# A change to a kernel

A Trainium2 kernel in Tile. Each change is traced through the code before it is run; then its result is given, and at the end why.

## The inputs

From the reference program:

~~~python
D_MODEL = 1024
BATCH = 1
SEQ = 1024
DEPTH = 2
LRU_WIDTH = D_MODEL
LRU_BLOCKS = 8
LRU_BLOCK = LRU_WIDTH // LRU_BLOCKS
CONV_WIDTH = 4
LRU_C = 8.0
HEAD_DIM = 64
N_Q_HEADS = D_MODEL // HEAD_DIM
N_KV_HEADS = 2
GQA_GROUP = N_Q_HEADS // N_KV_HEADS
ATTN_WIDTH = N_Q_HEADS * HEAD_DIM
KV_WIDTH = N_KV_HEADS * HEAD_DIM
WINDOW = 128
REL_BUCKETS = 32
REL_MAX_DIST = 128
CHUNK = 128
GMLP_WIDTH = 2 * D_MODEL
GMLP_GROUPS = 8
GMLP_GROUP_DIM = GMLP_WIDTH // GMLP_GROUPS
EPS = 1e-6
N_EVEN = (DEPTH + 1) // 2
N_ODD = DEPTH // 2
IN_A_SPLITS = (LRU_WIDTH, LRU_WIDTH, ATTN_WIDTH, KV_WIDTH, KV_WIDTH, ATTN_WIDTH)
IN_A_WIDTH = sum(IN_A_SPLITS)
OUT_A_WIDTH = LRU_WIDTH + ATTN_WIDTH
IN_C_WIDTH = 3 * GMLP_WIDTH
kernel_name = "hybrid_rglru_swa_sink_chunked_gmlp"
~~~

The reference program's inputs, by name, type and shape:

~~~text
x: float32 [1, 1024, 1024]
norm_a: float32 [1, 1024]
w_in_a: float32 [1, 1024, 4352]
conv_w: float32 [1, 4, 1024]
conv_b: float32 [1, 1024]
gate_a_w: float32 [1, 8, 128, 128]
gate_a_b: float32 [1, 1024]
gate_x_w: float32 [1, 8, 128, 128]
gate_x_b: float32 [1, 1024]
lru_lambda: float32 [1, 1024]
q_norm_g: float32 [1, 64]
k_norm_g: float32 [1, 64]
sinks: float32 [1, 16]
w_out_a: float32 [1, 2048, 1024]
rel_bias: float32 [32, 16]
norm_c: float32 [1, 1024]
w_in_c: float32 [1, 1024, 6144]
ln_v_g: float32 [1, 2048]
ln_v_b: float32 [1, 2048]
spatial_w: float32 [1, 8, 128, 128]
spatial_b: float32 [1, 8, 128]
w_out_c: float32 [1, 2048, 1024]
~~~

## The kernel

This version passes the check below. Parts that the changes do not touch are left out, as marked.

~~~python
import math
from contextlib import ExitStack
import numpy as np
import concourse.bass as bass
import concourse.tile as tile
from concourse import mybir
from concourse.masks import make_identity
from concourse._compat import with_exitstack
F32 = mybir.dt.float32
F32R = mybir.dt.float32r
AF = mybir.ActivationFunctionType
ALU = mybir.AluOpType
AX = mybir.AxisListType
ET = mybir.EngineType
P = 128
S = 1024
D = 1024
NT = S // P
KT = D // P
HD = 64
NH = 16
NKV = 2
EPS = 1e-6
SPLIT_STEPS = {(c, b): i + 4 * c for c in range(3) for b, i in ((2, 7), (3, 8), (4, 9), (6, 10))}
SPLIT_STEPS.update({(3, 1): 19, (3, 2): 20, (3, 3): 21, (3, 6): 22})
NEG = -1.0e30
C_ZA, C_GA, C_Q, C_K, C_V, C_GB = 0, 1024, 2048, 3072, 3200, 3328
W_IN_A = 4352
GW = 2048
NDIST = 383
R_CONV_W, R_CONV_B, R_GAB, R_GXB, R_LAM, R_LNG, R_LNB = 0, 32, 40, 48, 56, 64, 80
N_ROWS = 96
def bc(ap, pos, n):
    dims = [list(d) for d in ap.ap]
    dims.insert(pos, [0, n])
    return bass.AP(tensor=ap.tensor, offset=ap.offset, ap=dims)
def flip(ap):
    dims = [list(d) for d in ap.ap]
    step, n = dims[-1]
    dims[-1] = [-step, n]
    return bass.AP(tensor=ap.tensor, offset=ap.offset + step * (n - 1), ap=dims)
def rows_bc(ap, n):
    return bass.AP(tensor=ap.tensor, offset=ap.offset, ap=[[0, P], [1, n]])
# ... lines 44 to 48 left out
):
# ... lines 50 to 53 left out
    const = ctx.enter_context(tc.tile_pool(name="const", bufs=1))
    big = ctx.enter_context(tc.tile_pool(name="big", bufs=16))
    wpool = ctx.enter_context(tc.tile_pool(name="wpool", bufs=5))
    rawpool = ctx.enter_context(tc.tile_pool(name="rawpool", bufs=2))
    ps = ctx.enter_context(tc.tile_pool(name="ps", bufs=8, space=bass.MemoryType.PSUM))
    dram = ctx.enter_context(tc.tile_pool(name="dram", bufs=1, space=bass.MemoryType.DRAM))
    def bank(name):
        return ps.tile([P, 512], F32, tag="p", name=name)
    def big_tile(dt, name):
        return big.tile([P, 2048], dt, tag="m", name=name)
    specs = []
    index = {}
    def add_spec(key, src):
        index[key] = len(specs)
        specs.append(src)
    def cols_k4(w, kh, c0):
        return w[kh * 512:(kh + 1) * 512, c0:c0 + 256].rearrange("(k p) c -> p k c", p=P)
    def cols_k8(w, c0):
        return w[:, c0:c0 + P].rearrange("(k p) c -> p k c", p=P)
    def cols_k2(w, r0, c0):
        return w[r0:r0 + 256, c0:c0 + 512].rearrange("(k p) c -> p k c", p=P)
# ... lines 75 to 90 left out
    def fetch_weights(i):
        for j in range(len(raws), min(i, last_spec[0]) + 1):
            raws[j] = rawpool.tile([P, specs[j].shape[1], specs[j].shape[2]], F32, tag="raw", name=f"raw{j}")
            nc.sync.dma_start(out=raws[j], in_=specs[j])
    def load_weights(i, prefetch=True):
        for j in range(len(wtiles), min(i, last_spec[0]) + 1):
            fetch_weights(j)
            hi = wpool.tile(list(raws[j].shape), F32R, tag="wh", name=f"wh{j}")
            lo = wpool.tile(list(raws[j].shape), F32R, tag="wl", name=f"wl{j}")
            nc.scalar.copy(out=hi, in_=raws[j])
            nc.vector.tensor_tensor(out=lo, in0=raws[j], in1=hi.bitcast(F32), op=ALU.subtract)
            wtiles.append((hi, lo))
            if prefetch:
                fetch_weights(j + 2)
    def weight(*key):
        i = index[key]
        load_weights(i + ahead[0])
        return wtiles[i]
    def mm3(acc, lh, ll, rh, rl, first, last, shared=False):
        nc.tensor.matmul(acc, lhsT=lh, rhs=rh, start=first, stop=False, skip_group_check=shared)
        nc.tensor.matmul(acc, lhsT=lh, rhs=rl, start=False, stop=False, skip_group_check=shared)
        nc.tensor.matmul(acc, lhsT=ll, rhs=rh, start=False, stop=last, skip_group_check=shared)
    ident = const.tile([P, P], F32, name="ident")
    make_identity(nc, ident)
    half_neg = const.tile([P, 8], F32, name="half_neg")
    nc.vector.memset(half_neg, -0.5)
    pair_ones = const.tile([P, 2], F32, name="pair_ones")
# ... lines 118 to 120 left out
    def power_rsqrt(dst, mean, width, name):
        m = small.tile([P, width], F32, tag="rsq", name=name)
        nc.vector.tensor_scalar(out=m, in0=mean[0], scalar1=mean[1], scalar2=EPS, op0=ALU.mult, op1=ALU.add)
        nc.gpsimd.tensor_tensor(out=dst, in0=m, in1=half_neg[:, :width], op=ALU.pow)
    small = ctx.enter_context(tc.tile_pool(name="small", bufs=4))
    def norm_square(xt, t, pool):
        xs = pool.tile([P, D], F32, tag="x4k", name=f"nxs{t}", bufs=3)
        ss = small.tile([P, 1], F32, tag="nss", name=f"nss{t}")
        nc.scalar.activation(out=xs, in_=xt, func=AF.Square, accum_out=ss)
        return xs, ss
    def norm_root(ss, t):
        rs = small.tile([P, 1], F32, tag="nrs", name=f"nrs{t}")
        power_rsqrt(rs, (ss, 1.0 / D), 1, f"nm{t}")
        return rs
    def norm_rs(xt, t, pool):
        xs, ss = norm_square(xt, t, pool)
        return xs, norm_root(ss, t)
    def norm_mul(xt, xs, rs, gain, parts=1):
        n = D // parts
        for i in range(parts):
            sl = slice(i * n, (i + 1) * n)
            nc.vector.scalar_tensor_tensor(out=xs[:, sl], in0=xt[:, sl], scalar=rs, in1=gain[:, sl],
                                           op0=ALU.mult, op1=ALU.mult)
    def h_tiles(tag):
        return [[[big_tile(F32R, f"{tag}{part}{i}{j}").rearrange("p (k s) -> p k s", k=4) for j in range(2)]
                 for i in range(2)] for part in "hl"]
    def h_at(hs, k, s0, n):
        return hs[k // 4][s0 // 512][:, k % 4, s0 % 512:s0 % 512 + n]
    def norm_transpose(xs, name, hh, hl, t):
        for i in range(2):
            pt = bank(f"pt{name}_{i}")
            for k in range(4):
                nc.tensor.transpose(pt[:, k * P:(k + 1) * P], xs[:, (4 * i + k) * P:(4 * i + k + 1) * P], ident)
            src = pt.rearrange("p (k s) -> p k s", k=4)
            c0 = (t % 4) * P
            dst_h = hh[i][t // 4][:, :, c0:c0 + P]
            dst_l = hl[i][t // 4][:, :, c0:c0 + P]
            nc.scalar.copy(out=dst_h, in_=src)
            nc.vector.tensor_tensor(out=dst_l, in0=src, in1=dst_h.bitcast(F32), op=ALU.subtract)
            yield src
    def proj_stationary_w(acc, key, hh, hl, s0, k0=0, k1=8):
        wh, wl = weight(*key)
        for k in range(k0, k1):
            mm3(acc, wh[:, k, :], wl[:, k, :], h_at(hh, k, s0, 512), h_at(hl, k, s0, 512),
                k == 0, k == 7)
    hh, hl = h_tiles("h")
    cols = const.tile([P, N_ROWS], F32, name="cols")
    sink_bc = const.tile([P, NH], F32, name="sink_bc")
    gk2 = const.tile([P, HD], F32, name="gk2")
    c_full = const.tile([P, 8], F32, name="c_full")
    c_half = const.tile([P, 8], F32, name="c_half")
    rdram = dram.tile([NH, 384], F32, name="rdram")
    x1dram = dram.tile([S, D], F32, name="x1dram")
    vdram = dram.tile([8, P, NT, 256], F32, name="vdram")
    ydram = dram.tile([8, P, 2, S], F32, name="ydram")
    p0 = ExitStack()
    pre = p0.enter_context(tc.tile_pool(name="pre", bufs=1, reuse_waits="tile"))
    xps = {}
    def load_x(t):
        if t % 2 == 0:
            xps[t // 2] = big_tile(F32, f"xp{t // 2}").rearrange("p (t c) -> p t c", t=2)
        xt = xps[t // 2][:, t % 2, :]
        nc.sync.dma_start(out=xt, in_=x[t * P:(t + 1) * P, :])
        return xt
    manual = tc.manual_schedule(engines={ET.Activation, ET.DVE, ET.Pool, ET.SP})
    manual.__enter__()
    xts = [load_x(0), load_x(1)]
    gain_a = pre.tile([P, D], F32, name="gain_a")
# ... lines 189 to 191 left out
    gq_bc = pre.tile([P, HD], F32, name="gq_bc")
    gk_bc = pre.tile([P, HD], F32, name="gk_bc")
# ... lines 194 to 199 left out
    kv_rows = pre.tile([P, NT, 256], F32, name="kv_rows")
    def kv_pass(t, w_part, h_part, first, last):
        if first:
            kst[t] = bank(f"pk{t}")
        hs = (hh, hl)[h_part]
        for kh in range(2):
            w = weight("kv", kh)[w_part]
            for k in range(4):
                kk = kh * 4 + k
                nc.tensor.matmul(kst[t][:, :256], lhsT=h_at(hs, kk, t * P, P), rhs=w[:, k, :],
                                 start=first and kk == 0, stop=last and kk == 7)
    def kv_raw(t):
        kraw = kv_rows[:, t, :]
        nc.scalar.copy(out=kraw, in_=kst[t][:, :256])
        sq = pre.tile([P, P], F32, tag="ksq", name=f"ksq{t}", bufs=2)
        nc.vector.tensor_tensor(out=sq, in0=kraw[:, :P], in1=kraw[:, :P], op=ALU.mult)
        ss = small.tile([P, 2], F32, tag="kss", name=f"kss{t}")
        nc.vector.tensor_reduce(out=ss, in_=sq.rearrange("p (h d) -> p h d", d=HD), axis=AX.X, op=ALU.add)
        rs = small.tile([P, 2], F32, tag="krs", name=f"krs{t}")
        power_rsqrt(rs, (ss, 1.0 / HD), 2, f"km{t}")
        kst[t] = kraw, rs
    def v_split():
        v = kv_rows[:, :, P:2 * P].rearrange("p b (h d) -> p b h d", d=HD)
        more = pre.tile([P, NT - 1, NKV, HD], F32, name="v_diff")
        nc.scalar.copy(out=v_all[:, :, :, 0, :], in_=v)
        nc.gpsimd.tensor_tensor(out=more, in0=v[:, :NT - 1], in1=v[:, 1:], op=ALU.subtract)
        nc.gpsimd.tensor_tensor(out=v_all[:, :, :, 1, :], in0=v, in1=v_all[:, :, :, 0, :].bitcast(F32), op=ALU.subtract)
        nc.scalar.copy(out=v_more[:, 1:, :, 0, :], in_=more)
        nc.gpsimd.tensor_tensor(out=v_more[:, 1:, :, 1, :], in0=more, in1=v_more[:, 1:, :, 0, :].bitcast(F32),
                                op=ALU.subtract)
    def k_norm(t):
        kraw, rs = kst[t]
        kn = pre.tile([P, 2, HD], F32, tag="kn", name=f"kn{t}", bufs=2)
        for h in range(2):
            nc.vector.scalar_tensor_tensor(out=kn[:, h, :], in0=kraw[:, h * HD:(h + 1) * HD],
                                           scalar=rs[:, h:h + 1], in1=gk2, op0=ALU.mult, op1=ALU.mult)
        ks_h = pre.tile([P, 2, 2, HD], F32R, tag="ks_h", name=f"ks_h{t}", bufs=2)
        ks_l = pre.tile([P, 2, 2, HD], F32R, tag="ks_l", name=f"ks_l{t}", bufs=2)
        nc.scalar.copy(out=ks_h, in_=bc(kn, 2, 2))
        nc.gpsimd.tensor_tensor(out=ks_l, in0=bc(kn, 2, 2), in1=ks_h.bitcast(F32), op=ALU.subtract)
        kst[t] = ks_h, ks_l
    def k_transpose(t, ks_h, ks_l):
        pt = bank(f"pkt{t}")
        for h in range(2):
            for r, ks in enumerate((ks_h, ks_l)):
                nc.tensor.transpose(pt[:, (2 * h + r) * P:(2 * h + r + 1) * P],
                                    ks[:, h].bitcast(F32).rearrange("p r d -> p (r d)"), ident)
        for h in range(2):
            nc.scalar.copy(out=kt[h][:, :, t * P:(t + 1) * P],
                           in_=pt[:, h * 256:(h + 1) * 256].rearrange("p (r s) -> p r s", r=2))
    def col(r0, n):
        return cols[:, r0 + n:r0 + n + 1]
    rel_ext = pre.tile([33, NH], F32, name="rel_ext")
    oh = pre.tile([33, NDIST + 1], F32, name="oh")
    rows = pre.tile([N_ROWS, P], F32, name="rows")
    nc.vector.memset(rel_ext, NEG)
    def load_consts():
        nc.sync.dma_start(out=sink_bc, in_=rows_bc(sinks[0], NH))
        nc.sync.dma_start(out=rel_ext[0:32, :], in_=rel_bias)
        nc.sync.dma_start(out=oh, in_=onehot)
        for r0, src in ((R_CONV_B, conv_b), (R_GAB, gate_a_b), (R_GXB, gate_x_b), (R_LAM, lru_lambda)):
            nc.sync.dma_start(out=rows[r0:r0 + 8, :], in_=src[0].rearrange("(k p) -> k p", p=P))
        for r0, src in ((R_LNG, ln_v_g), (R_LNB, ln_v_b)):
            nc.sync.dma_start(out=rows[r0:r0 + 16, :], in_=src[0].rearrange("(k p) -> k p", p=P))
        nc.sync.dma_start(out=rows[R_CONV_W:R_CONV_W + 32, :],
                          in_=conv_w[0].rearrange("w (k p) -> (w k) p", p=P))
    def tail_consts():
        pb = bank("pb")
        nc.tensor.matmul(pb[:NH, :NDIST + 1], lhsT=rel_ext, rhs=oh, start=True, stop=True)
        rsb = pre.tile([NH, NDIST + 1], F32, name="rsb")
        nc.vector.tensor_copy(out=rsb, in_=pb[:NH, :NDIST + 1])
        nc.sync.dma_start(out=rdram, in_=rsb)
        pr = bank("pr")
        nc.tensor.transpose(pr[:, :N_ROWS], rows, ident[:N_ROWS, :N_ROWS])
        nc.vector.tensor_copy(out=cols, in_=pr[:, :N_ROWS])
    gb_acc = {}
    yb = [None] * 4
    def gb_step(c, f, half, khalf):
        if yb[c] is None:
            yb[c] = big_tile(F32, f"yb{c}").rearrange("p (f s) -> p f s", f=2)
        if khalf == 0:
            gb_acc[0] = bank(f"gb{c}_{f}_{half}")
        acc = gb_acc[0]
        proj_stationary_w(acc, ("gb", 2 * c + f), hh, hl, half * 512, khalf * 4, khalf * 4 + 4)
        return (yb[c][:, f, half * 512:(half + 1) * 512], acc) if khalf == 1 else None
    def gb_silu(c):
        nc.scalar.activation(out=yb[c], in_=yb[c], func=AF.Silu)
    def gb_part(c, f, half):
        for kh in range(2):
            evac = gb_step(c, f, half, kh)
        nc.scalar.copy(out=evac[0], in_=evac[1])
    def decay_consts():
        lam = cols[:, R_LAM:R_LAM + 8]
        sp = [const.tile([P, 8], F32, name=f"sp{i}") for i in range(5)]
# ... lines 294 to 311 left out
    def norm_next(t):
        if t < NT:
            xsr[t] = norm_rs(xts[t], t, pre)
    def mul_next(t):
        if t < NT:
            norm_mul(xts[t], *xsr[t], gain_a, parts=2 if t < 2 else 1)
    def transpose_next(t):
        if t < NT:
            list(norm_transpose(xsr[t][0], t, hh, hl, t))
# ... lines 321 to 336 left out
    for t in range(NT):
# ... lines 338 to 341 left out
        else:
# ... lines 343 to 347 left out
            k_norm(t - 1)
            if t == 2 or t == 3:
                load_weights(t)
            kv_pass(t, 0, 1, False, True)
        if t == 3:
            tail_consts()
        if t == 3 or t == 4:
            gb_part(0, t - 3, 0)
        if t >= 2:
# ... lines 357 to 365 left out
    decay_consts()
    manual.__exit__(None, None, None)
    p0.close()
    p1 = ExitStack()
    at = p1.enter_context(tc.tile_pool(name="at", bufs=2, reuse_waits="tile"))
# ... lines 371 to 373 left out
    def bias_tile(hp):
        if hp not in bias_tiles:
            bt = at.tile([P, 2, 256], F32, tag="bias", name=f"bias{hp}")
            src = bass.AP(tensor=rdram.tensor, offset=rdram.offset + hp * 2 * 384,
                          ap=[[1, P], [384, 2], [1, 256]])
            nc.sync.dma_start(out=bt, in_=src)
            bias_tiles[hp] = bt
        return bias_tiles[hp]
    q_state = {}
    def q_step(hc, j):
        c, half = divmod(hc, 2)
        p, kh = divmod(j, 2)
        if kh == 0:
            q_state["acc"] = bank(f"pq{hc}_{p}")
        proj_stationary_w(q_state["acc"], ("q", c, p), hh, hl, half * 512, kh * 4, kh * 4 + 4)
        return kh == 1
    def q_parts(hc, p):
        acc = q_state["acc"]
        if p == 0:
            q_state[hc] = at.tile([P, 4, 4, P], F32R, tag="qs", name=f"qs{hc}"), []
        qs = q_state[hc][0]
        def block(p0):
            return flip(acc[p0:p0 + HD, :].rearrange("p (b s) -> p b s", b=4))
        sq = at.tile([P, 4, P], F32, tag="sq", name=f"sq{hc}_{p}", bufs=1)
# ... lines 398 to 404 left out
    def q_stats(hc, p, sq):
        acc = bank(f"st{hc}_{p}")
        for b in range(4):
            nc.tensor.matmul(acc[:, 2 * b:2 * b + 2], lhsT=sq[:, b, :], rhs=pair_ones, start=True, stop=True)
        m = small.tile([P, 8], F32, tag="qm", name=f"qm{hc}_{p}", bufs=2)
        rs = small.tile([P, 8], F32, tag="qrs", name=f"qrs{hc}_{p}", bufs=5)
        rms = small.tile([P, 8], F32, tag="qrms", name=f"qrms{hc}_{p}", bufs=5)
        nc.vector.tensor_scalar(out=m, in0=acc[:, :8], scalar1=1.0 / HD, scalar2=EPS, op0=ALU.mult, op1=ALU.add)
        nc.gpsimd.tensor_tensor(out=rs, in0=m, in1=half_neg, op=ALU.pow)
        nc.gpsimd.tensor_tensor(out=rms, in0=m, in1=rs, op=ALU.mult)
        q_state[hc][1].append((rs, rms))
    def att_bias(u):
        c, b = units[u]
        k0 = 0 if b else P
        e = at.tile([P, 4, 256], F32, tag="e", name=f"e{u}", bufs=3)
# ... lines 420 to 429 left out
    def att_s(u):
# ... lines 431 to 437 left out
        mx = small.tile([P, 4], F32, tag="mx", name=f"mx{u}")
        nm = small.tile([P, 4], F32, tag="nm", name=f"nm{u}")
        sums = small.tile([P, 4], F32, tag="sums", name=f"sums{u}")
# ... lines 441 to 457 left out
        es = small.tile([P, 4], F32, tag="es", name=f"es{u}")
        nc.vector.tensor_tensor(out=es, in0=sink_bc[:, 4 * c:4 * c + 4], in1=nm, op=ALU.add)
        st["nm"], st["sums"], st["es"] = nm, sums, es
    def att_exp(u):
        st = state[u]
        e = st["e"][:, :, st["k0"]:256]
        nc.scalar.activation(out=st["es"], in_=st["es"], func=AF.Exp)
        for h in range(4):
            nc.scalar.activation(out=e[:, h], in_=e[:, h], func=AF.Exp,
                                 bias=st["nm"][:, h:h + 1], accum_out=st["sums"][:, h:h + 1])
    def att_add(u):
        e, st = state[u]["e"], state[u]
        p = st["p"] = e[:, :, 0:P] if units[u][1] else e[:, :, P:256]
        if units[u][1]:
            nc.gpsimd.tensor_tensor(out=p, in0=p, in1=e[:, :, P:256], op=ALU.add)
    def att_scale(u):
        st = state[u]
        p = st["p"]
        den = small.tile([P, 4], F32, tag="den", name=f"den{u}")
        nc.vector.tensor_tensor(out=den, in0=st["sums"], in1=st["es"], op=ALU.add)
        nc.vector.reciprocal(out=den, in_=den)
        nc.vector.tensor_tensor(out=p, in0=p, in1=bc(den, 2, P), op=ALU.mult)
    def att_pt(u):
# ... lines 481 to 485 left out
        ph, pl = [at.tile([P, 2, 2, P], F32R, tag=f"p{r}", name=f"p{r}{u}", bufs=1) for r in "hl"]
# ... lines 487 to 490 left out
        if units[u][1]:
            for r, part in zip("hl", st["parts"]):
                m = at.tile([P, 512], F32R, tag=f"m{r}", name=f"m{r}{u}", bufs=1)
# ... lines 494 to 496 left out
    def att_pv(u):
        c, b = units[u]
        st = state[u]
        acc = bank(f"pv{u}")
        terms = [(v_all, part) for part in st["parts"]] + [(v_more, part) for part in st["before"]]
        for n, (v, part) in enumerate(terms):
            nc.tensor.matmul(acc, lhsT=v[:, b, c // 2].rearrange("p r d -> p (r d)"), rhs=part, start=n == 0,
                             stop=n == len(terms) - 1)
        ot = at.tile([P, 256], F32, tag="ot", name=f"ot{u}", bufs=1)
        nc.scalar.copy(out=ot[0:HD, :], in_=acc[HD:P, 0:256])
        nc.scalar.copy(out=ot[HD:P, :], in_=acc[0:HD, 256:512])
        st["acc"], st["ot"] = acc, ot
    def att_out(u):
        c, b = units[u]
        acc, ot = state[u]["acc"], state[u]["ot"]
        nc.vector.tensor_tensor(out=ot[0:HD, :], in0=acc[0:HD, 0:256], in1=ot[0:HD, :], op=ALU.add)
        nc.vector.tensor_tensor(out=ot[HD:P, :], in0=acc[HD:P, 256:512], in1=ot[HD:P, :], op=ALU.add)
        y = yb[c][:, :, b * P:(b + 1) * P]
        nc.gpsimd.tensor_tensor(out=y, in0=flip(ot.rearrange("p (j s) -> p j s", j=2)), in1=y, op=ALU.mult)
        state[u] = None
    za0 = [None]
    mix_acc = {}
    def mix_a_part(n, kind, half, khalf):
        if khalf == 0:
            mix_acc[n, kind, half] = bank(f"{kind}{n}_{half}")
        proj_stationary_w(mix_acc[n, kind, half], (kind, n), hh, hl, half * 512, khalf * 4, khalf * 4 + 4)
    def mix_a_product(n, kind):
        for half in range(2):
            for kh in range(2):
                mix_a_part(n, kind, half, kh)
    def mix_a_first(b):
        if b == 0:
            za0[0] = big_tile(F32, "za0").rearrange("p (i s) -> p i s", i=2)
        i, half, kh = b // 4, (b // 2) % 2, b % 2
        mix_a_part(0, ("za", "ga")[i], half, kh)
        return (za0[0][:, i, half * 512:(half + 1) * 512], mix_acc[0, ("za", "ga")[i], half]) if kh else None
    NU = len(units)
    manual = tc.manual_schedule(engines={ET.Activation, ET.DVE, ET.Pool})
    manual.__enter__()
    for j in range(2):
        q_step(0, j)
# ... lines 538 to 548 left out
    for t in range(NU + 2):
# ... lines 550 to 583 left out
        if t >= 2:
            att_out(t - 2)
    manual.__exit__(None, None, None)
    p1.close()
    const_c = ctx.enter_context(tc.tile_pool(name="const_c", bufs=1))
    def load_x1(src, tiles):
        for i in range(len(tiles), len(tiles) + 2):
            xt = big_tile(F32, "x1").rearrange("p (t c) -> p t c", t=2)
            nc.sync.dma_start(out=xt, in_=src[i * 256:(i + 1) * 256, :].rearrange("(t p) c -> p t c", p=P))
            tiles.append(xt)
    def split_a(hi, lo, src):
        hi, lo = [part.rearrange("p (k s) -> p k s", k=2) for part in (hi, lo)]
        nc.scalar.copy(out=hi, in_=src)
        nc.vector.tensor_tensor(out=lo, in0=src, in1=hi.bitcast(F32), op=ALU.subtract)
        return hi, lo
    def split_b(src, name):
        hi = wpool.tile([P, 2, 512], F32R, tag="wh", name=f"wh_{name}")
        lo = wpool.tile([P, 2, 512], F32R, tag="wl", name=f"wl_{name}")
        nc.scalar.copy(out=hi, in_=src)
        nc.vector.tensor_tensor(out=lo, in0=src, in1=hi.bitcast(F32), op=ALU.subtract)
        return hi, lo
    def load_quarter(alloc, w, r0, nh):
        ts = []
        for j in range(2):
            ts.append(alloc(j))
            nc.sync.dma_start(out=ts[j], in_=cols_k2(w, r0 + 256 * j, nh * 512))
        return ts
    def raw_quarter(w, r0, nh, name):
        return load_quarter(lambda j: rawpool.tile([P, 2, 512], F32, tag="raw", name=f"{name}{j}"), w, r0, nh)
    def winograd(acc_tiles, pool_of, w, parts, b11, first_a, done, after, finish):
# ... lines 614 to 619 left out
        t = [b11[0], None]
        b = {}
        xs = {}
        loaded = [0]
        def load_b(s):
            while loaded[0] <= min(s, len(turns) - 1):
                i, n = turns[loaded[0]]
                for name in needs[i]:
                    kh, nh = int(name[1]) - 1, int(name[2]) - 1
                    b[n, name] = load_quarter(
                        lambda j: pool_of().tile([P, 2, 512], F32, tag="braw", name=f"{name}_{i}{n}_{j}", bufs=4),
                        w, parts[n][0] + kh * 512, nh)
                if (i, n) == (1, 0):
                    t[1] = load_quarter(lambda j: pool_of().tile([P, 2, 512], F32, tag="t1", name=f"b11_{j}", bufs=2),
                                        w, parts[1][0], 0)
                loaded[0] += 1
        def combine(eng, dst, p, q, op):
            for j in range(2):
                eng.tensor_tensor(out=dst[j], in0=p[j], in1=q[j], op=op)
        def quarter(n, kh, h):
            return [parts[n][1](2 * kh + j)[:, :, h * 512:(h + 1) * 512] for j in range(2)]
        def sums_a(n, i):
            a11, a21, a12, a22 = [quarter(n, kh, h) for kh in range(2) for h in range(2)]
            if i == 1:
                xs[n] = [pool_of().tile([P, 2, 512], F32, tag="x4k", name=f"sa{n}_{j}", bufs=3) for j in range(2)]
                combine(nc.vector, xs[n], a21, a22, add)
            elif i == 2:
                combine(nc.vector, a21, a11, a21, sub)
                combine(nc.vector, a11, xs[n], a11, sub)
            else:
                combine(nc.vector, a12, a12, a11, sub)
        early = {1: [(0, 1)], 2: [(0, 2)], 3: [(1, 1)], 4: [(1, 2)], 5: [(0, 4)], 7: [(1, 4)]}
        def sources(i, n):
            if i == 0:
                return quarter(n, 0, 0), b11[n], None
            if i == 1:
                return quarter(n, 1, 0), b[n, "b21"], None
            if i == 2:
                return xs[n], t[n], (b[n, "b12"], t[n])
            if i == 3:
                return quarter(n, 0, 0), t[n], (b[n, "b22"], t[n])
            if i == 4:
                return quarter(n, 1, 0), b[n, "b22"], None
            if i == 5:
                return quarter(n, 0, 1), b[n, "b11"], (t[n], b[n, "b11"])
            return quarter(n, 1, 1), t[n], (b[n, "b21"], t[n])
        def operands(s):
            load_b(s + 1)
            src_a, src_b, of = sources(*turns[s])
            pa, pb = [], []
            for j in range(2):
                if of:
                    nc.vector.tensor_tensor(out=src_b[j], in0=of[0][j], in1=of[1][j], op=sub)
                if s == 0 and j == 0:
                    pa.append(first_a)
                else:
                    parts_tile = big_tile(F32R, f"wa{s}_{j}")
                    pa.append(split_a(parts_tile[:, :1024], parts_tile[:, 1024:], src_a[j]))
                pb.append(split_b(src_b[j], f"w{s}_{j}"))
            return pa, pb
        sets = {}
        manual = tc.manual_schedule(engines={ET.Activation, ET.DVE, ET.Pool, ET.SP})
        manual.__enter__()
        ops = operands(0)
        count = len(turns)
        for s, (i, n) in enumerate(turns):
            nxt = operands(s + 1) if s + 1 < count else None
            if s != 5:
                for args in early.get(s, []):
                    sums_a(*args)
            pa, pb = ops
            bank_set, adds, (ih, nh) = plan[i]
            if not adds and n == 0:
                sets[bank_set] = [bank(f"m{s}_{m}") for m in range(4)]
            accs = sets[bank_set]
            order = [(j, m) for m in range(4) for j in range(2)] if s == count - 1 else \
                [(j, m) for j in range(2) for m in range(4)]
            for j, m in order:
                for k in range(2):
                    sl = slice(m * P, (m + 1) * P)
                    mm3(accs[m], pa[j][0][:, k, sl], pa[j][1][:, k, sl], pb[j][0][:, k, :], pb[j][1][:, k, :],
                        not adds and n == 0 and j == 0 and k == 0, n == 1 and j == 1 and k == 1, shared=True)
                if j == 1 and n == 1:
                    tok = 4 * ih + m
                    dst = acc_tiles[tok // 2][:, tok % 2, nh * 512:(nh + 1) * 512]
                    nc.vector.tensor_tensor(out=dst, in0=accs[m], in1=dst, op=add)
                    if i in (1, 4, 5, 6):
                        done(tok, nh, dst)
                after(s, j, m)
            if s == 5:
                for args in early[s]:
                    sums_a(*args)
            ops = nxt
        finish()
        manual.__exit__(None, None, None)
    ahead[0] = 4
    ya = [None] * 4
    p3 = ExitStack()
    ma = p3.enter_context(tc.tile_pool(name="ma", bufs=1, reuse_waits="tile"))
    def mix_a_conv(n):
        if n == 0:
            z = za0[0][:, 0, :]
        else:
            z = ma.tile([P, S], F32, tag="z", name=f"z{n}")
            for h in range(2):
                nc.scalar.copy(out=z[:, h * 512:(h + 1) * 512], in_=mix_acc[n, "za", h])
        xa = ma.tile([P, S], F32, tag="xa", name=f"xa{n}", bufs=2)
        nc.scalar.activation(out=xa, in_=z, func=AF.Identity, scale=col(R_CONV_W + 24, n), bias=col(R_CONV_B, n))
        for d in range(1, 4):
            nc.vector.scalar_tensor_tensor(out=xa[:, d:], in0=z[:, :S - d], scalar=col(R_CONV_W + 8 * (3 - d), n),
                                           in1=xa[:, d:], op0=ALU.mult, op1=ALU.add)
        return xa
    def mix_a_split(n, xa):
        xh = ma.tile([P, S], F32R, tag="xh", name=f"xh{n}")
        xl = ma.tile([P, S], F32R, tag="xl", name=f"xl{n}")
        nc.scalar.copy(out=xh, in_=xa)
        nc.vector.tensor_tensor(out=xl, in0=xa, in1=xh.bitcast(F32), op=ALU.subtract)
        return xa, xh, xl
    def mix_a_silu(n):
        sg = ma.tile([P, S], F32, tag="sg", name=f"sg{n}")
        if n % 2 == 0:
            ya[n // 2] = big_tile(F32, f"ya{n // 2}").rearrange("p (f s) -> p f s", f=2)
        y = ya[n // 2][:, n % 2, :]
        for h in range(2):
            sl = slice(h * 512, (h + 1) * 512)
            ga = mix_acc[n, "ga", h] if n else za0[0][:, 1, sl]
            nc.scalar.activation(out=sg[:, sl], in_=ga, func=AF.Sigmoid)
            nc.vector.tensor_tensor(out=y[:, sl], in0=ga, in1=sg[:, sl], op=ALU.mult)
        return y
    def mix_a_gate_weights(n):
        gr = ma.tile([P, 2, P], F32, tag="gr", name=f"gr{n}")
        nc.sync.dma_start(out=gr[:, 0, :], in_=gate_a_w[0, n])
        nc.sync.dma_start(out=gr[:, 1, :], in_=gate_x_w[0, n])
        gh = ma.tile([P, 2, P], F32R, tag="gh", name=f"gh{n}")
        gl = ma.tile([P, 2, P], F32R, tag="gl", name=f"gl{n}")
        nc.scalar.copy(out=gh, in_=gr)
        nc.vector.tensor_tensor(out=gl, in0=gr, in1=gh.bitcast(F32), op=ALU.subtract)
        return gh, gl
    def mix_a_gates(n, xa, xh, xl, weights=None):
        gh, gl = weights or mix_a_gate_weights(n)
        r = ma.tile([P, S], F32, tag="r", name=f"r{n}", bufs=2)
        it = ma.tile([P, S], F32, tag="it", name=f"it{n}")
        for j, (dst, brow) in enumerate(((r, R_GAB), (it, R_GXB))):
            for h in range(2):
                sl = slice(h * 512, (h + 1) * 512)
                acc = bank(f"gt{n}_{j}_{h}")
                mm3(acc, gh[:, j, :], gl[:, j, :], xh[:, sl], xl[:, sl], True, True)
                nc.scalar.activation(out=dst[:, sl], in_=acc, func=AF.Sigmoid, bias=col(brow, n))
        return r, it, xa
    def mix_a_tanh(n, r):
        em = ma.tile([P, S], F32, tag="sg", name=f"em{n}")
        nc.scalar.activation(out=em, in_=r, func=AF.Tanh, scale=c_half[:, n:n + 1])
        return em
    def mix_a_scan(n, r, it, xa, em=None):
        em = em or mix_a_tanh(n, r)
        nc.scalar.activation(out=r, in_=r, func=AF.Exp, scale=c_full[:, n:n + 1])
        nc.vector.scalar_tensor_tensor(out=em, in0=r, scalar=1.0, in1=em, op0=ALU.add, op1=ALU.mult)
        nc.gpsimd.tensor_tensor(out=it, in0=it, in1=xa, op=ALU.mult)
        nc.vector.scalar_tensor_tensor(out=r, in0=em, scalar=2.0, in1=em, op0=ALU.add, op1=ALU.mult)
        nc.scalar.activation(out=r, in_=r, func=AF.Sqrt, scale=-1.0)
        nc.vector.tensor_scalar(out=em, in0=em, scalar1=1.0, scalar2=None, op0=ALU.add)
        nc.vector.tensor_tensor(out=it, in0=it, in1=r, op=ALU.mult)
        nc.vector.tensor_tensor_scan(out=r, data0=em, data1=it, initial=0.0, op0=ALU.mult, op1=ALU.add)
        return r
    def mix_a_out(y, r):
        nc.gpsimd.tensor_tensor(out=y, in0=y, in1=r, op=ALU.mult)
    manual = tc.manual_schedule(engines={ET.Activation, ET.DVE})
    manual.__enter__()
    for half, kh in ((0, 1), (1, 0), (1, 1)):
        mix_a_part(2, "za", half, kh)
    conv = mix_a_conv(0)
    split = mix_a_split(0, conv)
    weights = mix_a_gate_weights(0)
    ys = [mix_a_silu(0)]
    conv = mix_a_conv(1)
    for kh in range(2):
        mix_a_part(2, "ga", 0, kh)
    gates = mix_a_gates(0, *split, weights)
    ys.append(mix_a_silu(1))
    em = mix_a_tanh(0, gates[0])
    split = mix_a_split(1, conv)
    manual.__exit__(None, None, None)
    mix_a_out(ys[0], mix_a_scan(0, *gates, em))
    for kh in range(2):
        mix_a_part(2, "ga", 1, kh)
    conv = mix_a_conv(2)
    gates = mix_a_gates(1, *split)
    split = mix_a_split(2, conv)
    mix_a_out(ys[1], mix_a_scan(1, *gates))
    for n in range(3, 8):
        mix_a_product(n, "za")
        conv = mix_a_conv(n)
        if n < 7:
            y = mix_a_silu(n - 1)
        gates = mix_a_gates(n - 1, *split)
        split = mix_a_split(n, conv)
        r = mix_a_scan(n - 1, *gates)
        if n < 7:
            mix_a_out(y, r)
        if n < 6:
            mix_a_product(n, "ga")
    mix_a_product(6, "ga")
    mix_a_out(mix_a_silu(6), r)
    r = mix_a_scan(7, *mix_a_gates(7, *split))
    b11 = raw_quarter(w_out_a, 1024, 0, "rawa")
    first = split_a(ma.tile([P, S], F32R, tag="xh", name="first_a0"), ma.tile([P, S], F32R, tag="xl", name="first_a1"),
                    yb[0][:, :, 0:512])
    mix_a_product(7, "ga")
    mix_a_out(mix_a_silu(7), r)
    p3.close()
    p4 = ExitStack()
    late = {"po": p4.enter_context(tc.tile_pool(name="po", bufs=1, reuse_waits="tile"))}
    h1h, h1l = [[None] * 2 for _ in range(2)], [[None] * 2 for _ in range(2)]
    st_all = const_c.tile([P, NT, 8, 6], F32, name="st_all")
    def v_stats(t, g, src):
        for i in range(2):
            nc.vector.bn_stats(out=st_all[:, t, g + i, :], in_=src[:, i * 256:(i + 1) * 256])
    def v_tile(t):
        acc = bank(f"v0_{t}")
        for k in range(8):
            wh, wl = weight("v", k // 2)
            mm3(acc, h_at(h1h, k, t * P, P), h_at(h1l, k, t * P, P), wh[:, k % 2, :], wl[:, k % 2, :],
                k == 0, k == 7)
        vst = late["vp"].tile([P, 1024], F32, tag="vst", name=f"vst{t}", bufs=4)[:, :512]
        nc.scalar.copy(out=vst, in_=acc)
        v_stats(t, 0, acc)
        nc.sync.dma_start(out=vdram[0:2, :, t, :].rearrange("g p c -> p g c"),
                          in_=vst.rearrange("p (g c) -> p g c", g=2))
    def x1_row(t):
        return x1[t // 2][:, t % 2, :]
    def norm_c_transpose(t):
        for hs, part in ((h1h, "h"), (h1l, "l")):
            for i in range(2):
                if hs[i][t // 4] is None:
                    hs[i][t // 4] = big_tile(F32R, f"g{part}{i}{t // 4}").rearrange("p (k s) -> p k s", k=4)
        return list(norm_transpose(x1_row(t), f"c{t}", h1h, h1l, t))
    def x1_done(t, nh, dst):
        if nh == 1 - t // 4:
            xt = x1_row(t)
            nc.sync.dma_start(out=x1dram[t * P:(t + 1) * P, :], in_=xt)
            ss = norm_square(xt, f"c{t}", late["po"])[1]
            rs = []
            norms.append([0, lambda: rs.append(norm_root(ss, f"c{t}")),
                          lambda: norm_mul(xt, xt, rs[0], late["gain_c"])])
    norms = []
    def norms_step(least):
        for one in norms:
            one[0] += 1
            if one[0] > least and len(one) > 1:
                one.pop(1)()
    def out_a_after(s, j, m):
        norms_step(1)
        if s == 0 and j == 0 and m == 0:
            load_x1(x, x1)
        if s == 7 and (j, m) == (0, 0):
            late["gain_c"] = late["po"].tile([P, D], F32, tag="gain_c", name="gain_c")
            nc.sync.dma_start(out=late["gain_c"], in_=rows_bc(norm_c[0], D))
        if s == 12 and j == 1 and m in (1, 3):
            norm_c_transpose(m // 2)
        if s == 13 and j == 1 and m in (0, 1):
            norm_c_transpose(2 + m)
    b11_tile = big_tile(F32, "b11a").rearrange("p (j k s) -> p j k s", j=2, k=2)
    b11 = b11, load_quarter(lambda j: b11_tile[:, j], w_out_a, 0, 0)
    x1 = []
    load_x1(x, x1)
    winograd(x1, lambda: late["po"], w_out_a, [(1024, yb.__getitem__), (0, ya.__getitem__)], b11, first, x1_done,
             out_a_after, lambda: [norms_step(0) for _ in range(2)])
    last_spec[0] = len(specs) - 1
    p4.close()
    p5 = ExitStack()
    late["vp"] = p5.enter_context(tc.tile_pool(name="vp", bufs=1, reuse_waits="tile"))
    tsum = [[None] * 2 for _ in range(4)]
    t2_tiles = [late["vp"].tile([P, 2, 4, P], F32, tag=f"vsum{i}", name=f"t2w{i}") for i in range(2)]
    t2_whole = [t2_tiles[i // 2][:, i % 2] for i in range(4)]
    def token_split(i, c, src):
        for r, part in enumerate("hl"):
            if tsum[i][r] is None:
                tsum[i][r] = big_tile(F32R, f"t{i}{part}").rearrange("p (k s) -> p k s", k=4)
        hi, lo = [part[:, :, c * P:(c + 1) * P] for part in tsum[i]]
        nc.scalar.copy(out=hi, in_=src)
        nc.vector.tensor_tensor(out=lo, in0=src, in1=hi.bitcast(F32), op=ALU.subtract)
    def token_sums(c, banks):
        b12, b22 = banks
        b11h, b11l = [part[0][0][:, :, c * P:(c + 1) * P].bitcast(F32) for part in (h1h, h1l)]
        t1, t3 = [late["vp"].tile([P, 4, P], F32, tag="sum", name=f"t{i}w{c}", bufs=4) for i in (1, 3)]
        t2 = t2_whole[c]
        nc.scalar.copy(out=t3, in_=b12)
        nc.vector.tensor_tensor(out=t1, in0=b12, in1=b11h, op=ALU.subtract)
        nc.vector.tensor_tensor(out=t1, in0=t1, in1=b11l, op=ALU.subtract)
        nc.vector.tensor_tensor(out=t2, in0=b22, in1=t1, op=ALU.subtract)
        token_split(0, c, t1)
        nc.vector.tensor_tensor(out=t3, in0=b22, in1=t3, op=ALU.subtract)
        token_split(1, c, t2)
        token_split(2, c, t3)
    def token_sum_last(c):
        b21h, b21l = [part[1][0][:, :, c * P:(c + 1) * P].bitcast(F32) for part in (h1h, h1l)]
        t2 = t2_whole[c]
        nc.vector.tensor_tensor(out=t2, in0=b21h, in1=t2, op=ALU.subtract)
        nc.vector.tensor_tensor(out=t2, in0=t2, in1=b21l, op=ALU.add)
        token_split(3, c, t2)
    def v_operands(vc):
        raw = []
        for d in range(2):
            for kh in range(2):
                pool, tag = (late["vp"], f"raw{kh}") if d else (rawpool, "raw")
                raw.append(pool.tile([P, 4, 256], F32, tag=tag, name=f"rawv{vc}_{d}{kh}"))
                nc.sync.dma_start(out=raw[-1], in_=cols_k4(w_in_c, kh, GW + vc * 512 + d * 256))
        a11, a12, a21, a22 = raw
        sums, ops = [], []
        def make(i):
            if i == 2:
                sums.extend(late["vp"].tile([P, 4, 256], F32, tag=f"vsum{j}", name=f"vs{vc}_{j}") for j in range(2))
                nc.vector.tensor_tensor(out=sums[0], in0=a21, in1=a22, op=ALU.add)
                nc.vector.tensor_tensor(out=sums[1], in0=sums[0], in1=a11, op=ALU.subtract)
            elif i == 4:
                nc.vector.tensor_tensor(out=a11, in0=a11, in1=a21, op=ALU.subtract)
            elif i == 5:
                nc.vector.tensor_tensor(out=a12, in0=a12, in1=sums[1], op=ALU.subtract)
            src = [a11, a12, *sums[::-1], a11, a12, a22][i] if i > 1 else raw[i]
            hi = wpool.tile([P, 4, 256], F32R, tag="wh", name=f"whv{vc}_{i}")
            lo = wpool.tile([P, 4, 256], F32R, tag="wl", name=f"wlv{vc}_{i}")
            nc.scalar.copy(out=hi, in_=src)
            nc.vector.tensor_tensor(out=lo, in0=src, in1=hi.bitcast(F32), op=ALU.subtract)
            ops.append((hi, lo))
        return ops, make
    manual = tc.manual_schedule(engines={ET.Activation, ET.DVE, ET.Pool, ET.SP})
    manual.__enter__()
    for t in range(4):
        v_tile(t)
        token_sums(t, norm_c_transpose(4 + t))
    for t in range(4, NT):
        v_tile(t)
        if t == 4:
            ops, make = v_operands(1)
            make(0)
        token_sum_last(t - 4)
    b11, b21, b22 = [(h1h[i][j], h1l[i][j]) for i, j in ((0, 0), (1, 0), (1, 1))]
    bops = {"b11": b11, "b21": b21, "b22": b22, "t1": tsum[0], "t2": tsum[1], "t3": tsum[2], "t4": tsum[3]}
    plan = [(0, False, "b11"), (1, False, "b21"), (0, True, "t2"), (2, False, "t1"), (0, True, "t3"), (2, True, "b22"),
            (0, True, "t4")]
    def run(steps):
        for f, *args in steps:
            f(*args)
    def v_chunk(vc, ops, steps):
        sets = [[bank(f"v{vc}_{j}_{i}") for i in range(2)] for j in range(3)]
        vs = [late["vp"].tile([P, 1024], F32, tag="vst", name=f"vst{vc}_{j}", bufs=4) for j in range(4)]
        for i, (j, adds, bop) in enumerate(plan):
# ... lines 967 to 975 left out
            for h in range(2):
                dst = vs[q][:, h * 512:(h + 1) * 512]
                if first or i == 6:
                    nc.scalar.copy(out=dst, in_=sets[j][h])
                else:
# ... lines 981 to 988 left out
    def group_operands(kind, g):
        c0 = (2 * GW if kind == "g" else 0) + g * 256
        raw = []
        for kh in range(2):
            raw.append(rawpool.tile([P, 4, 256], F32, tag="raw", name=f"raw{kind}{g}_{kh}"))
# ... lines 994 to 997 left out
        def add_up(i):
            sums.append(late["vp"].tile([P, 4, P], F32, tag="sum", name=f"s{i}{kind}{g}", bufs=4))
            p, q, op = ((a21, a22, ALU.add), (sums[0], a11, ALU.subtract), (a11, a21, ALU.subtract),
                        (a12, sums[1 % len(sums)], ALU.subtract))[i]
            nc.vector.tensor_tensor(out=sums[i], in0=p, in1=q, op=op)
        def split(i):
            srcs = (a11, a12) if i == 0 else (a22,) if i == 3 else (sums[1], sums[0]) if i == 1 else sums[2:]
            hi = wpool.tile([P, 2, 4, P], F32R, tag="wh", name=f"wh{kind}{g}_{i}")
            lo = wpool.tile([P, 2, 4, P], F32R, tag="wl", name=f"wl{kind}{g}_{i}")
            for j, src in enumerate(srcs):
                nc.scalar.copy(out=hi[:, j], in_=src)
                nc.vector.tensor_tensor(out=lo[:, j], in0=src, in1=hi[:, j].bitcast(F32), op=ALU.subtract)
                ops.append((hi[:, j], lo[:, j]))
        steps = {0: [(add_up, 0), (add_up, 1)], 1: [(split, 0), (add_up, 2)], 2: [(add_up, 3)], 3: [(split, 1)],
                 5: [(split, 2)], 6: [(split, 3)]}
        return ops, steps
    order = [(kind, g) for g in range(8) for kind in "gu"]
# ... lines 1015 to 1019 left out
        def load_next():
            if vc < 3:
                v_chunk_steps["next"] = v_operands(vc + 1)
            else:
                following.extend(group_operands(*order[0]))
                for i, part in {0: 2, 1: 2, 2: 3, 3: 3, 5: 5, 6: 6}.items():
                    steps.setdefault(part, []).extend(following[1].get(i, []))
        def make_next(i):
            v_chunk_steps["next"][1](i)
# ... lines 1029 to 1040 left out
    gp = late["vp"] = p5.enter_context(tc.tile_pool(name="gp", bufs=1, reuse_waits="tile"))
    mv = const.tile([P, NT, 2], F32, name="mv")
    rstd = const.tile([P, NT], F32, name="rstd")
    for t in range(NT):
        nc.vector.bn_aggr(out=mv[:, t, :], in_=st_all[:, t].rearrange("p a b -> p (a b)"))
    shift = const.tile([P, NT], F32, name="shift")
    power_rsqrt(rstd, (mv[:, :, 1], 1.0), NT, "lnm")
    nc.vector.scalar_tensor_tensor(out=shift, in0=mv[:, :, 0], scalar=-1.0, in1=rstd, op0=ALU.mult, op1=ALU.mult)
    ws_raw = gp.tile([P, 8, P], F32, name="ws_raw")
    sb_all = gp.tile([P, 8 * P], F32, name="sb_all")
    ws_t = gp.tile([P, 8, P], F32, name="ws_t")
    offset = gp.tile([P, 16, P], F32, name="offset")
    ones = gp.tile([P, P], F32, name="ones")
# ... lines 1054 to 1056 left out
    def spatial_mask():
        nc.gpsimd.affine_select(out=ws_raw, in_=ws_raw, pattern=[[0, 8], [-1, P]], compare_op=ALU.is_ge, fill=0.0,
                                base=0, channel_multiplier=1)
    def spatial_transpose(i):
        pt = bank(f"pw{i}")
        for j in range(4):
            nc.tensor.transpose(pt[:, j * P:(j + 1) * P], ws_raw[:, 4 * i + j, :], ident)
        nc.scalar.copy(out=ws_t[:, 4 * i:4 * i + 4, :], in_=pt.rearrange("p (g t) -> p g t", g=4))
    def spatial_offset(i):
        pr = bank(f"rw{i}")
        nc.tensor.matmul(pr, lhsT=ones, rhs=ws_t[:, 4 * i:4 * i + 4, :].rearrange("p g t -> p (g t)"), start=True,
                         stop=True)
        for j in range(8):
            g = 4 * i + j // 2
            nc.vector.scalar_tensor_tensor(out=offset[:, 8 * i + j, :], in0=pr[:, (j // 2) * P:(j // 2 + 1) * P],
                                           scalar=col(R_LNB, 8 * i + j), in1=sb_all[:, g * P:(g + 1) * P],
                                           op0=ALU.mult, op1=ALU.add)
    vgs = {}
    def load_v(g):
        vgs[g] = big_tile(F32, f"vg{g}").rearrange("p (t c) -> p t c", t=NT)
        nc.sync.dma_start(out=vgs[g], in_=vdram[g])
    def group_norm(t, g):
        vv = vgs[g][:, t, :]
        nc.scalar.activation(out=vv, in_=vv, func=AF.Identity, scale=rstd[:, t:t + 1], bias=shift[:, t:t + 1])
    def group_product(kind, g, ops, done, steps):
        accs = [bank(f"{kind}{g}_{i}") for i in range(3)]
        for i, (j, adds, bop) in enumerate(plan):
            acc = accs[j]
            (ah, al), (bh, bl) = ops[i], bops[bop]
            for k in range(4):
                mm3(acc, ah[:, k, :], al[:, k, :], bh[:, k, :], bl[:, k, :], not adds and k == 0, k == 3, shared=True)
            done(i, acc)
            run(steps.get(i, []))
# ... lines 1090 to 1092 left out
        def done(i, acc):
            if i in (0, 2, 3):
                nc.scalar.copy(out={0: c11, 2: c12, 3: c22}[i], in_=acc)
            elif i == 6:
                nc.scalar.activation(out=c21, in_=acc, func=AF.Silu)
            else:
                c = {1: c11, 4: c22, 5: c12}[i]
                nc.vector.tensor_tensor(out=c, in0=acc, in1=c, op=ALU.add)
                nc.scalar.activation(out=c, in_=c, func=AF.Silu)
        group_product("g", g, ops, done, steps)
        return sg
    def group_u(g, ops, sg, steps):
        us = [gp.tile([P, 512], F32, tag="ug", name=f"ug{g}_{i}", bufs=4) for i in range(4)]
        c11, c12, c21, c22 = us
        gates = [sg[:, d, h, :] for d in range(2) for h in range(2)]
        def done(i, acc):
            if i in (0, 2, 3):
                nc.scalar.copy(out={0: c11, 2: c12, 3: c22}[i], in_=acc)
            elif i == 6:
                nc.vector.tensor_tensor(out=c21, in0=acc, in1=gates[2], op=ALU.mult)
            else:
                j = {1: 0, 4: 3, 5: 1}[i]
                nc.vector.tensor_tensor(out=us[j], in0=acc, in1=us[j], op=ALU.add)
                nc.vector.tensor_tensor(out=us[j], in0=us[j], in1=gates[j], op=ALU.mult)
        group_product("u", g, ops, done, steps)
        return us
    def group_spatial(g, d, half, ug):
        y = gp.tile([P, 4, P], F32, tag="yt", name=f"yt{g}_{d}_{half}", bufs=2)
        acc = bank(f"s{g}_{d}_{half}")
        for i in range(4):
            nc.tensor.matmul(acc[:, i * P:(i + 1) * P], lhsT=vgs[g][:, half * 4 + i, d * P:(d + 1) * P],
                             rhs=ws_t[:, g, :], start=True, stop=True)
        nc.vector.scalar_tensor_tensor(out=y, in0=acc.rearrange("p (c t) -> p c t", c=4), scalar=col(R_LNG, 2 * g + d),
                                       in1=bc(offset[:, 2 * g + d, :], 1, 4), op0=ALU.mult, op1=ALU.add)
        nc.vector.tensor_tensor(out=ug, in0=y.rearrange("p c t -> p (c t)"), in1=ug, op=ALU.mult)
        nc.sync.dma_start(out=ydram[g, :, d, half * 512:(half + 1) * 512], in_=ug)
    yg = {}
    def load_y(g):
        yg[g] = big_tile(F32, f"yg{g}").rearrange("p (f s) -> p f s", f=2)
        nc.sync.dma_start(out=yg[g], in_=ydram[g])
    spatial = []
    load_v(0)
    for n, (kind, g) in enumerate(order):
        nxt, steps = following
        if kind == "g":
            for i, args in enumerate(spatial):
# ... lines 1139 to 1146 left out
        else:
# ... lines 1148 to 1153 left out
            spatial = [(g, d, half, us[2 * d + half]) for d, half in ((0, 0), (0, 1), (1, 1), (1, 0))]
        ops = nxt
        following = group_operands(*order[n + 2]) if n + 2 < len(order) else (None, {})
    load_y(0)
    for args in spatial:
        group_spatial(*args)
    manual.__exit__(None, None, None)
    b11 = raw_quarter(w_out_c, 0, 0, "rawc")
    load_y(1)
# ... lines 1163 to 1169 left out
    sp = ctx.enter_context(tc.tile_pool(name="sp", bufs=1, reuse_waits="tile"))
# ... lines 1171 to 1174 left out
    def store(t, n, dst):
        nc.sync.dma_start(out=out[t * P:(t + 1) * P, n * 512:(n + 1) * 512], in_=dst)
    def out_c_after(s, j, m):
        if s < 2 and j == 0 and m == 0:
            load_y(6 + s)
        if s == 2 and j == 0 and m == 0:
            load_x1(x1dram, x2)
# ... lines 1182 to 1198 left out
_INS = ['x', 'norm_a', 'w_in_a', 'conv_w', 'conv_b', 'gate_a_w', 'gate_a_b', 'gate_x_w', 'gate_x_b',
        'lru_lambda', 'q_norm_g', 'k_norm_g', 'sinks', 'w_out_a', 'rel_bias', 'norm_c', 'w_in_c', 'ln_v_g',
        'ln_v_b', 'spatial_w', 'spatial_b', 'w_out_c']
_OUTS = [((1, 1024, 1024), 'float32')]
def kernel(**inputs):
# ... lines 1204 to 1212 left out
    for name, a in given.items():
        arrays[f"in_{name}_dram"] = a
        args.append(nc.dram_tensor(f"in_{name}_dram", a.shape, _mybir.dt.from_np(a.dtype), kind="ExternalInput").ap())
    for i, (shape, dtype) in enumerate(_OUTS):
        dt = _mybir.dt.from_np(_np.dtype(dtype))
        args.append(nc.dram_tensor(f"out_{i}_dram", shape, dt, kind="ExternalOutput").ap())
# ... lines 1219 to 1224 left out
~~~

## The check

Each version is built for the chip and then run in the instruction-level simulator with its race detector on. The run must end, and the outputs must be finite and agree with the reference within bounds. A version can fail by a data race, a semaphore race, a deadlock, NaN or inf, wrong values, a read of memory that it has not written, or a refusal by the build. The simulator fills memory that was never written with NaN and refuses most reads of bytes that still belong to an earlier tile. Tile gives a tile its slot at its first write; tiles of one tag take their slots in the order in which the code first writes them, while other ready work may be reordered; a deadlock over slots is found when the kernel is built.

## Change 1, to the kernel above

~~~diff
--- before.py
+++ after.py
@@ -770,17 +770,21 @@
         em = ma.tile([P, S], F32, tag="sg", name=f"em{n}")
         nc.scalar.activation(out=em, in_=r, func=AF.Tanh, scale=c_half[:, n:n + 1])
         return em
-    def mix_a_scan(n, r, it, xa, em=None):
-        em = em or mix_a_tanh(n, r)
+    def mix_a_decay(n, r, it, xa, em):
         nc.scalar.activation(out=r, in_=r, func=AF.Exp, scale=c_full[:, n:n + 1])
         nc.vector.scalar_tensor_tensor(out=em, in0=r, scalar=1.0, in1=em, op0=ALU.add, op1=ALU.mult)
         nc.gpsimd.tensor_tensor(out=it, in0=it, in1=xa, op=ALU.mult)
         nc.vector.scalar_tensor_tensor(out=r, in0=em, scalar=2.0, in1=em, op0=ALU.add, op1=ALU.mult)
+    def mix_a_states(r, it, em):
         nc.scalar.activation(out=r, in_=r, func=AF.Sqrt, scale=-1.0)
         nc.vector.tensor_scalar(out=em, in0=em, scalar1=1.0, scalar2=None, op0=ALU.add)
         nc.vector.tensor_tensor(out=it, in0=it, in1=r, op=ALU.mult)
         nc.vector.tensor_tensor_scan(out=r, data0=em, data1=it, initial=0.0, op0=ALU.mult, op1=ALU.add)
         return r
+    def mix_a_scan(n, r, it, xa, em=None):
+        em = em or mix_a_tanh(n, r)
+        mix_a_decay(n, r, it, xa, em)
+        return mix_a_states(r, it, em)
     def mix_a_out(y, r):
         nc.gpsimd.tensor_tensor(out=y, in0=y, in1=r, op=ALU.mult)
     manual = tc.manual_schedule(engines={ET.Activation, ET.DVE})
@@ -797,15 +801,19 @@
     gates = mix_a_gates(0, *split, weights)
     ys.append(mix_a_silu(1))
     em = mix_a_tanh(0, gates[0])
+    weights = mix_a_gate_weights(1)
     split = mix_a_split(1, conv)
-    manual.__exit__(None, None, None)
-    mix_a_out(ys[0], mix_a_scan(0, *gates, em))
     for kh in range(2):
         mix_a_part(2, "ga", 1, kh)
+    mix_a_decay(0, *gates, em)
     conv = mix_a_conv(2)
-    gates = mix_a_gates(1, *split)
+    nxt = mix_a_gates(1, *split, weights)
+    states = mix_a_states(*gates[:2], em)
+    em = mix_a_tanh(1, nxt[0])
+    manual.__exit__(None, None, None)
+    mix_a_out(ys[0], states)
     split = mix_a_split(2, conv)
-    mix_a_out(ys[1], mix_a_scan(1, *gates))
+    mix_a_out(ys[1], mix_a_scan(1, *nxt, em))
     for n in range(3, 8):
         mix_a_product(n, "za")
         conv = mix_a_conv(n)
~~~

### Trace

1. The diff, in order.
 - `mix_a_scan` is cut into `mix_a_decay` (Exp on `r`, `em` product, Pool `it*xa`, `r` product) and `mix_a_states` (Sqrt, `em+1`, `it*r`, scan). A wrapper of the old name remains. Tiles: `r`, `it`, `em` (tag `sg`), `xa`.
 - `weights = mix_a_gate_weights(1)` is hoisted before `mix_a_split(1, conv)`: tags `gr`, `gh`, `gl`.
 - `manual.__exit__` moves down. Inside the manual section now stand the last `mix_a_part(2, "ga", 1, kh)`, `mix_a_decay(0)`, `mix_a_conv(2)`, `mix_a_gates(1)`, `mix_a_states` of block 0 and `mix_a_tanh(1)`. Tags: `z`, `xa`, `r`, `it`, `sg`, PSUM tag `p`.
 - `mix_a_out(ys[0], states)` and the scan of block 1 follow the exit, the latter with `nxt` and `em`.

2. The split of the function, taken as arithmetic. Are all ten operations still there, in dependency order? Decay: Exp, `em=(r+1)*em`, `it*=xa`, `r=(em+2)*em`. States: Sqrt with scale -1, `em+=1`, `it*=r`, scan into `r`. Old and new lists match. For block 0, `mix_a_decay(0, *gates, em)` unpacks `gates = r, it, xa`, and `mix_a_states(*gates[:2], em)` receives `r`, `it`. The wrapper passes `r, it, xa, em` in the declared order. No value changes.

3. The hoisted weights. Pool `ma` has `bufs=1`, so `gr1`, `gh1`, `gl1` reuse the slots of `gr0`, `gh0`, `gl0`. The DMA into `gr1` needs the ACT copy and DVE subtract of `gr0`, both earlier. The ACT copy into `gh1` needs the `mm3` reads of `gh0` in `mix_a_gates(0)`. Can those matmuls finish? They need `gh0`, `gl0`, `xh0`, `xl0` (all written earlier) and banks whose sigmoids stand earlier on ACT. The copy comes after every sigmoid of block 0. This closes, and `xh1`, `xl1` in `mix_a_split(1, conv)` close on the same matmuls.

4. PSUM tag `p`, eight banks. Before `mix_a_conv(1)` the held accumulators are block 1's `za` and `ga` (four) and block 2's `za` (two), as far as printed. The copies of conv 1 free two; `mix_a_part(2, "ga", 0, kh)` takes one, leaving three for the four gate banks of block 0, which turn over through ACT sigmoids. `mix_a_silu(1)` frees the two `ga` banks of block 1 before `mix_a_part(2, "ga", 1, kh)` takes another. Conv 2 then frees the two `za` banks ahead of `mix_a_gates(1)`. At the gates of block 1 only two `ga` banks of block 2 are held. Banks do not stop anything here.

5. `mix_a_conv(2)` after `mix_a_decay(0)`. `xa` has `bufs=2`: `xa0`, `xa1`, so `xa2` takes the slot of `xa0`. Its readers are `mix_a_split(0)` and the Pool line `in0=it, in1=xa` in decay. Does the ACT Identity into `xa2` wait on anything behind it? The Pool product needs `it0` (sigmoids already issued) and `xa0`; Pool is not in `engines={ET.Activation, ET.DVE}` and has no later ACT input for this operation. `z2` takes the slot of `z1`, read by conv 1's Identity and DVE taps, earlier. Closed.

6. `mix_a_gates(1, *split, weights)` before `mix_a_states` of block 0. Tiles: `r` has `bufs=2`, so `r1` gets the second slot while `r0` lives. And `it`? The line is `it = ma.tile([P, S], F32, tag="it", name=f"it{n}")`, with no `bufs`; the pool is `tc.tile_pool(name="ma", bufs=1, reuse_waits="tile")`. One slot.
 - `it0` is first written by the block 0 sigmoids, then by the Pool product in decay.
 - Its remaining accesses are in `mix_a_states`: `nc.vector.tensor_tensor(out=it, in0=it, in1=r, op=ALU.mult)` and the scan with `data1=it`. Both now follow `mix_a_gates(1)`.
 - `it1` is first written in `mix_a_gates(1)`, at `j=1, h=0`: `nc.scalar.activation(out=dst[:, sl], in_=acc, func=AF.Sigmoid, ...)`.

7. Can the single `it` slot change hands? ACT order within the manual section is: Exp(`r0`), conv 2 (copies, Identity), sigmoid `r1` h=0, h=1, sigmoid `it1` h=0, h=1, Sqrt(`r0`), Tanh(`em1`). The sigmoid into `it1` h=0 needs the release of `it0`, which comes after the DVE scan. The scan needs the DVE product `it0*r0`, whose `in1=r` is the output of Sqrt(`r0`). Sqrt stands on ACT two instructions behind the waiting sigmoid. The section names ACT and DVE as manually ordered, so Sqrt is not pulled ahead of it; the Trainium skill's PSUM page also gives the ScalarE queue as strict FIFO. The cycle is sigmoid(`it1`) → scan(`it0`) → Sqrt(`r0`) → sigmoid(`it1`).
 Could a different half or reordering avoid it? A tile owns its slot whole, so h=0 alone blocks. Pool freedom does not help, because the ring consists of ACT and DVE work. Before the change the whole scan of block 0 preceded the gates of block 1, so `it0` was finished first.

8. The remaining places. `mix_a_tanh(1, nxt[0])` takes tag `sg`, one slot: `em0` is last read by the scan, which is coded earlier, so that order is sound if reached. `states` is `r0`, read by `mix_a_out` on Pool after the section; the next `r` tile, `r2`, comes after it in code. `mix_a_scan(1, *nxt, em)` receives a given `em`, so no second Tanh is issued. These add no second fault.

9. Weighing. The arithmetic, weights, banks, `xa`, `r` and `sg` all close. The `it` tag does not: two live tiles, one slot, and the release lies behind the request on an engine with fixed order. It holds on every schedule permitted by the manual section and should be met when slots are resolved at build, before any value is computed. The forecast is a deadlock over the slot of `it`.

Verdict before the run: it deadlocks (chance of passing: 3 in 100).

### Result

The version deadlocked.

~~~text
DeadlockException: Deadlock detected!
Tile it1_4307 (needed by I-4322, InstActivation from kernel.py::767) is waiting for a slot of tag 'it' of pool 'ma' (bufs=1); all of that tag's slots are held by it0_4230.
Tile r2_4426 (needed by I-4432, InstActivation from kernel.py::767) is waiting for a slot of tag 'r' of pool 'ma' (bufs=2); all of that tag's slots are held by r0_4229, r1_4306.
Tile wh30_4520 (needed by I-4522, InstTensorCopy from kernel.py::100) is waiting for a slot of tag 'wh' of pool 'wpool' (bufs=5); all of that tag's slots are held by wh25_4119, wh26_4125, wh27_4199, wh28_4350, wh29_4464.
Tile xa3_4408 (needed by I-4409, InstActivation from kernel.py::727) is waiting for a slot of tag 'xa' of pool 'ma' (bufs=2); all of that tag's slots are held by xa1_4193, xa2_4301.
Tile ga3_0_4463 (needed by I-4470, InstMatmult from kernel.py::110) is waiting for a slot of tag 'p' of pool 'ps' (bufs=8); all of that tag's slots are held by ga2_0_4198, ga2_1_4269, gt1_1_0_4318, gt1_1_1_4323, gt2_0_0_4428, gt2_0_1_4433, gt2_1_0_4438, gt2_1_1_4443.
Tile raw32_4524 (needed by I-4525, InstDMACopy from kernel.py::94) is waiting for a slot of tag 'raw' of pool 'rawpool' (bufs=2); all of that tag's slots are held by raw30_4354, raw31_4468.
Tile gr5_4917 (needed by I-4918, InstDMACopy from kernel.py::751) is waiting for a slot of tag 'gr' of pool 'ma' (bufs=1); all of that tag's slots are held by gr4_4756.
Tile gh4_4759 (needed by I-4761, InstTensorCopy from kernel.py::755) is waiting for a slot of tag 'gh' of pool 'ma' (bufs=1); all of that tag's slots are held by gh3_4591.
If the tiles on a line above must be live at the same time, raise bufs= for their tag or give some of them another tag.
  line 1227, in kernel: with _tile.TileContext(nc, schedule_with_timeline_sim=True) as tc:
~~~

## Trying a fix

Step 7 found it: `it1_4307` (I-4322, line 767) waits for tag `it`, `bufs=1`, held by `it0_4230`; the other lines of the message are further waits. Block 1 needs another slot: tag `z`, dead after conv 2, spares the 4 KiB of `bufs=2`.

~~~diff
--- before.py
+++ after.py
@@ -759,5 +759,5 @@
         gh, gl = weights or mix_a_gate_weights(n)
         r = ma.tile([P, S], F32, tag="r", name=f"r{n}", bufs=2)
-        it = ma.tile([P, S], F32, tag="it", name=f"it{n}")
+        it = ma.tile([P, S], F32, tag="z" if n == 1 else "it", name=f"it{n}")
         for j, (dst, brow) in enumerate(((r, R_GAB), (it, R_GXB))):
             for h in range(2):
~~~

`it1` now waits only for `z2`, whose Identity and DVE taps precede block 1's gates, so Sqrt of block 0 becomes reachable. Tag `z` passes from `z2` to `it1` to `z3`; `z3` belongs to conv 3, coded after the scan that ends `it1`, and `it2` follows `it0`. Shapes match, so space is unchanged. The new risk is `za3` holding its banks longer, but block 1's scan needs no bank. A pass is likely. Chance of passing: 88 in 100.

The patched version passed the check.

The pass confirms that a separate slot for `it1` cures the fault, with the coded order of block 1's gates and block 0's states kept; the patched version was not run on a chip. It adds an order: `z3` in `mix_a_conv(3)` must now wait for the scan of block 1. Raising `bufs` of tag `it` would be another place to mend, but it needs 4 KiB more per partition and was not run.

## Why change 1 failed

The deciding rule: a slot changes hands only after the old tile's last use, so neither that use nor anything which it needs may stand behind the new tile's first write on an engine of fixed order. The single slot comes from the `it` line and its pool; the fixed order from `manual_schedule`. In the original kernel `mix_a_scan(0, *gates, em)` stood ahead of `mix_a_gates(1, *split)`, which protected the slot.

On a chip. The build stops while the instructions are being ordered, so no program exists and nothing reaches a chip.

The trace in hindsight. The forecast was right. Step 7 decided it, on the slot facts of step 6.

Step 2, "all ten operations": the old body has eight after the Tanh, nine with it, and the step itself lists eight; the order it compares is right.

Step 5, "Its readers are `mix_a_split(0)` and the Pool line": the conv taps also read `in1=xa[:, d:]`, earlier, so its conclusion stands.

The message settles two doubts: the `xa` slots are held by `xa1` and `xa2`, so `xa0` was released, and block 1's `gt1_1_0` and `gt1_1_1` got banks. Step 4's starting banks rest partly on left-out lines, as it says. Step 8 found no second fault, and the patched version passed with none showing.

To carry over. When a function is split and another block's work is put between its halves inside a `manual_schedule` section, check each tag whose next tile must wait for an earlier tile's slot: the old tile's last use, and every instruction on the fixed engines that it depends on, must not be queued behind the new tile's first write, or behind work that waits for it.
